# A change to a kernel

A Trainium2 kernel in Tile. Each change is traced through the code before it is run; then its result is given, and at the end why.

## The inputs

From the reference program:

~~~python
D_MODEL = 1024
BATCH = 1
SEQ = 512
DEPTH = 2
PLE_DIM = 256
N_MIXERS = 2
N_FOX_LAYERS = (DEPTH + 1) // 2
N_DIL_LAYERS = DEPTH // 2
FOX_HEADS = 16
FOX_HEAD_DIM = D_MODEL // FOX_HEADS
FOX_WIDTH = FOX_HEADS * FOX_HEAD_DIM
FOX_IN = 4 * FOX_WIDTH + FOX_HEADS
QUERY_BLOCK = 128
FORGET_BIAS_CENTER = 2.0
DIL_PATTERN = ((128, 1), (512, 4), (2048, 16))
DIL_GROUPS = len(DIL_PATTERN)
DIL_HEADS_PER_GROUP = 8
DIL_HEAD_DIM = D_MODEL // DIL_HEADS_PER_GROUP
DIL_HEADS = DIL_GROUPS * DIL_HEADS_PER_GROUP
DIL_QKV = DIL_HEADS * DIL_HEAD_DIM
DIL_WIDTH = DIL_HEADS_PER_GROUP * DIL_HEAD_DIM
DIL_IN = 3 * DIL_QKV + DIL_WIDTH
ALIBI_MAX_EXP = 8.0
RMS_EPS = 1e-6
kernel_name = "fox_dilated_hybrid_trunk"
_drawn_inputs = setup_inputs
def setup_inputs(seed: int = 0) -> dict:
    key = jax.random.key(seed)
    ks = jax.random.split(key, 14)
    f32 = jnp.float32
    nrm = lambda k, shape, fan_in: jax.random.normal(k, shape, f32) * fan_in ** -0.5
    return {
        "x": jax.random.normal(ks[0], (BATCH, SEQ, D_MODEL), f32),
        "p": jax.random.normal(ks[1], (DEPTH, BATCH, SEQ, PLE_DIM), f32),
        "fox_norm": 1.0 + 0.02 * jax.random.normal(ks[2], (N_FOX_LAYERS, D_MODEL), f32),
        "fox_w_in": nrm(ks[3], (N_FOX_LAYERS, D_MODEL, FOX_IN), D_MODEL),
        "fox_b_f": FORGET_BIAS_CENTER + 0.5 * jax.random.normal(ks[4], (N_FOX_LAYERS, FOX_HEADS), f32),
        "fox_w_out": nrm(ks[5], (N_FOX_LAYERS, FOX_WIDTH, D_MODEL), FOX_WIDTH),
        "dil_norm": 1.0 + 0.02 * jax.random.normal(ks[6], (N_DIL_LAYERS, D_MODEL), f32),
        "dil_w_in": nrm(ks[7], (N_DIL_LAYERS, D_MODEL, DIL_IN), D_MODEL),
        "dil_w_out": nrm(ks[8], (N_DIL_LAYERS, DIL_WIDTH, D_MODEL), DIL_WIDTH),
        "ple_w_up": nrm(ks[9], (DEPTH, PLE_DIM, D_MODEL), PLE_DIM),
        "ple_w_gate": nrm(ks[10], (DEPTH, D_MODEL, D_MODEL), D_MODEL),
        "final_norm": 1.0 + 0.02 * jax.random.normal(ks[11], (D_MODEL,), f32),
    }
def setup_inputs(seed=0):
    import zlib
    import numpy as np
    out = dict(_drawn_inputs(seed))
    spreads = {}
    factors = {'fox_norm': 7.237, 'dil_norm': 8.0, 'final_norm': 2.831}
    for name, (base, spread) in spreads.items():
        noise = np.random.default_rng([zlib.crc32(name.encode()), seed]).standard_normal(out[name].shape)
        drawn = base * np.exp(spread * noise) if base else spread * noise
        out[name] = __import__('jax').numpy.asarray(drawn.astype(out[name].dtype))
    for name, factor in factors.items():
        out[name] = (out[name] * factor).astype(out[name].dtype)
    return out
~~~

## The kernel

This version passes the check below. Parts that the changes do not touch are left out, as marked.

~~~python
from collections import deque
from contextlib import ExitStack
import concourse.bass as bass
import concourse.tile as tile
from concourse import mybir
from concourse._compat import with_exitstack
F32 = mybir.dt.float32
F32R = mybir.dt.float32r
I32 = mybir.dt.int32
AF = mybir.ActivationFunctionType
OP = mybir.AluOpType
PS = bass.MemoryType.PSUM
P, T, D, KT, NB = 128, 512, 1024, 8, 4
C = 512
BIG = 1e30
EPS = 1e-6
def f32(ap):
    return ap.bitcast(F32)
@with_exitstack
def trunk_kernel(ctx, tc, x, p, fox_norm, fox_w_in, fox_b_f, fox_w_out, dil_norm, dil_w_in,
                 dil_w_out, ple_w_up, ple_w_gate, final_norm, out):
    nc = tc.nc
    PE, ACT, DVE, POOL, SP = nc.tensor, nc.scalar, nc.vector, nc.gpsimd, nc.sync
    base = ctx.enter_context(tc.tile_pool(name="base", bufs=1))
    ps = ctx.enter_context(tc.tile_pool(name="ps", bufs=1, space=PS))
    dram = ctx.enter_context(tc.tile_pool(name="dram", bufs=1, space=bass.MemoryType.DRAM))
    uid = [0]
    def nm(s):
        uid[0] += 1
        return f"{s}_{uid[0]}"
    def bank(i):
        return ps.tile([P, 512], F32, tag=f"bank{i}", bufs=1, name=nm("ps"))
    class Stream:
        RAW, SPLIT, AHEAD, EARLY = 3, 5, 3, 1
        def __init__(self):
            self.items, self.raw, self.parts = [], {}, {}
            self.nd = self.ns = self.nu = 0
        def add(self, w, k0, nk, c0, cw, pad=0):
            self.items.append((w, k0, nk, c0, cw, pad))
            return len(self.items) - 1
        def _load(self, i):
            w, k0, nk, c0, cw, pad = self.items[i]
            t = base.tile([P, nk, pad or cw], F32, tag="wraw", bufs=self.RAW, name=nm("wraw"))
# ... lines 44 to 53 left out
        def _split(self, i):
            self._part(i, slice(None))
            self.raw.pop(i)
        def _part(self, i, k):
            t = self.raw[i]
            if i not in self.parts:
                self.parts[i] = tuple(base.tile(list(t.shape), F32R, tag=n, bufs=self.SPLIT, name=nm(n))
                                      for n in ("whi", "wlo"))
            hi, lo = self.parts[i]
            ACT.activation(hi[:, k], t[:, k], AF.Copy)
            DVE.tensor_tensor(lo[:, k], t[:, k], f32(hi)[:, k], OP.subtract)
        def first(self, k):
            self._part(0, slice(k, k + 1))
            if k == 1:
                self.raw.pop(0)
                self.ns = 1
        def pair(self, ia, ib, pool):
# ... lines 71 to 76 left out
            def split(src, n):
                hi = base.tile([P, KT, P], F32R, tag="whi", bufs=self.SPLIT, name=nm("whi"))
                lo = base.tile([P, KT, P], F32R, tag="wlo", bufs=self.SPLIT, name=nm("wlo"))
                ACT.activation(hi[:, :n], src, AF.Copy)
                DVE.tensor_tensor(lo[:, :n], src, f32(hi[:, :n]), OP.subtract)
                return [(hi[:, i:i + 4], lo[:, i:i + 4]) for i in range(0, n, 4)]
            a11, a12 = split(ra, KT)
            s1, s2 = (pool.tile([P, KT, P], F32, tag=f"ws{i}", bufs=1, name=nm("ws")) for i in range(2))
# ... lines 85 to 92 left out
        def quad(self, i0, pool):
# ... lines 94 to 98 left out
            def split(src):
                hi = base.tile([P, 4, 256], F32R, tag="whi", bufs=self.SPLIT, name=nm("whi"))
                lo = base.tile([P, 4, 256], F32R, tag="wlo", bufs=self.SPLIT, name=nm("wlo"))
                ACT.activation(hi, src, AF.Copy)
                DVE.tensor_tensor(lo, src, f32(hi), OP.subtract)
                return hi, lo
            def temp(i):
                return pool.tile([P, 4, 256], F32, tag=f"ws{i}", bufs=1, name=nm("ws"))
# ... lines 107 to 123 left out
        def prefetch(self, n):
            while self.nd < min(n, len(self.items)):
                self._load(self.nd)
                self.nd += 1
        def get(self, i):
            assert i == self.nu, (i, self.nu)
            self.nu += 1
            e = i + 1 + self.EARLY
            while self.ns < min(e, len(self.items)) and self.ns not in paired:
                self.prefetch(self.ns + 1)
                self._split(self.ns)
                self.ns += 1
            self.prefetch(i + 1 + self.AHEAD)
            return self.parts.pop(i)
# ... lines 138 to 140 left out
    def tok_granules(w, c0, nk=KT):
        return [ws.add(w, k, 2, c0, 512) for k in range(0, nk, 2)]
    def feat_granule(w, c0):
        return ws.add(w, 0, KT, c0, P)
# ... lines 145 to 153 left out
    g_fo = [tok_granules(fox_w_out[0], c * 512) for c in range(2)]
    g_g0 = [tok_granules(ple_w_gate[0], c * 512) for c in range(2)]
    g_up1 = [ws.add(ple_w_up[1], 0, 2, c * 512, 512) for c in range(2)]
    QUADS = ((0, 2), (1, 1), (1, 2))
    g_dv, g_dq, g_dk, g_dz = {}, {}, {}, {}
    z_after = {0: (0, 1), 2: (2, 3), 4: (4, 5), 7: (6, 7)}
    for hf in range(2):
# ... lines 161 to 179 left out
        def __init__(self):
            self.q, self.t, self.gens = deque(), 0, deque()
        def push(self, fn, lag=0):
            self.q.append((self.t + lag, fn))
        def tick(self, n=1.0):
            self.t += 1
            while self.q and self.q[0][0] <= self.t:
                self.q.popleft()[1]()
        def flush(self):
            while self.q:
                self.q.popleft()[1]()
    side = Side()
    chain = deque()
    def step(n=1):
        for _ in range(n):
            while chain:
                try:
                    next(chain[0])
                    break
                except StopIteration:
                    chain.popleft()
    def drive(main, steps=1, at={}):
        for i, _ in enumerate(main):
            side.tick()
            step(steps if isinstance(steps, int) else steps[i])
            if i in at:
                at[i]()
    def finish():
        while chain:
            step()
    tok = [0, 1, 2, 3]
    def token_rows(act, granules, lhs, evac, group=1, nk=KT, halves=False):
        tiles = [None] * NB
        assert not halves or group >= len(granules)
        ng = len(granules)
        for g0 in range(0, ng, group):
            parts = {}
            for b in range(NB):
                if tiles[b] is None:
                    tiles[b] = bank(tok[b])
                end = g0 + group >= ng
                cols = ((0, 256), (256, 512)) if halves and b == NB - 1 and end else ((0, 512),)
                for c0, c1 in cols:
                    for gi in range(g0, min(g0 + group, ng)):
                        if gi not in parts:
                            parts[gi] = ws.get(granules[gi])
                        wh, wl = parts[gi]
                        if gi == 0 and c0 > 0:
                            tiles[b] = rotate(tr)
                        o = tiles[b][:, c0:c1]
                        for kk in range(2):
                            k = 2 * gi + kk
                            xh, xl = lhs(act[0], k, b), lhs(act[1], k, b)
                            first, last = k == 0, k == nk - 1
                            PE.matmul(o, xh, wh[:, kk, c0:c1], start=first, stop=False)
                            PE.matmul(o, xh, wl[:, kk, c0:c1], start=False, stop=False)
                            PE.matmul(o, xl, wh[:, kk, c0:c1], start=False, stop=last)
                        if gi == ng - 1:
                            if len(cols) > 1:
                                evac(b, o, c0, c1)
                            else:
                                evac(b, o)
                        yield
    def blk(a, k, b):
        return a[:, k, b * P:(b + 1) * P]
    def residue(a, k, r):
        return a[:, k, :].rearrange("p (i r) -> p i r", r=4)[:, :, r]
    mm, tr = [0, 1], [4, 5]
    def rotate(banks):
        banks.append(banks.pop(0))
        return bank(banks[-1])
    def feature_rows(act, granule, evac):
        wh, wl = ws.get(granule)
        t = rotate(mm)
        for k in range(KT):
            xh, xl = act[0][:, k, :], act[1][:, k, :]
            PE.matmul(t, wh[:, k, :], xh, start=(k == 0), stop=False)
            PE.matmul(t, wh[:, k, :], xl, start=False, stop=False)
            PE.matmul(t, wl[:, k, :], xh, start=False, stop=(k == KT - 1))
            if k % 2 == 1:
                if k == KT - 1:
                    evac(t)
                yield
    def pair_rows(xb, ia, ib, pool, dst_a, dst_b):
        a11, a12, a22, s1, s2, s3, s4 = ws.pair(ia, ib, pool)
        b1, b2, b3, b4 = (rotate(mm)[:, :256] for _ in range(4))
        p1, u2, u4 = (pool.tile([P, 256], F32, tag=f"sum{i}", bufs=1, name=nm("sum")) for i in range(3))
        def product(o, a, b, first, last):
            for k in range(4):
                ah, al, bh, bl = a[0][:, k, :], a[1][:, k, :], b[0][:, k, :], b[1][:, k, :]
                PE.matmul(o, ah, bh, start=(first and k == 0), stop=False, skip_group_check=not first)
                PE.matmul(o, ah, bl, start=False, stop=False, skip_group_check=not first)
                PE.matmul(o, al, bh, start=False, stop=(last and k == 3), skip_group_check=not first)
        def add(dst, bank_, other):
            d, v = dst
            last["sum"] = DVE.tensor_tensor(d, v(bank_), v(other), OP.add)
        plain = lambda t: t
        product(b1, a11, xb["11"], True, True)
        ACT.activation(p1, b1, AF.Copy)
        yield
        product(b2, s2, xb["t2"], True, True)
        add((u2, plain), b2, p1)
        yield
        product(b4, s1, xb["t1"], True, True)
        add((u4, plain), b4, u2)
        yield
        product(b3, s3, xb["t3"], True, True)
        add(dst_b(1), b3, u4)
        yield
        product(b1, a12, xb["21"], False, True)
        d, v = dst_a(0)
        ACT.activation(d, v(b1), AF.Copy)
        yield
        product(b4, s4, xb["22"], False, True)
        add(dst_a(1), b4, u2)
        yield
        product(b3, a22, xb["t4"], False, True)
        add(dst_b(0), b3, u2)
        yield
    def quad_rows(xb, i0, pool, temps, v):
        combos = ws.quad(i0, pool)
        ready = deque()
        b1, b2, b3, b4 = (rotate(mm) for _ in range(4))
        p1, u2, u4 = temps
        def dst(cols, h):
            return v[:, 2 * h:2 * h + 2, 256 * cols:256 * cols + 256]
        def halves(t):
            return t.rearrange("p (r c) -> p r c", r=2)
        def product(o, n, first):
            while len(ready) < 5:
                c = next(combos, None)
                if c is None:
                    break
                ready.append(c)
            wh, wl = ready.popleft()
            for r in range(2):
                oo = o[:, r * 256:(r + 1) * 256]
                for k in range(4):
                    xh, xl = (a[:, k, :, r] for a in xb[n])
                    PE.matmul(oo, xh, wh[:, k, :], start=first and r == 0 and k == 0, stop=False,
                              skip_group_check=True)
                    PE.matmul(oo, xh, wl[:, k, :], start=False, stop=False, skip_group_check=True)
                    PE.matmul(oo, xl, wh[:, k, :], start=False, stop=(k == 3), skip_group_check=True)
        product(b1, "11", True)
        ACT.activation(p1, b1, AF.Copy)
        yield
        product(b2, "t2", True)
        DVE.tensor_tensor(u2, b2, p1, OP.add)
        yield
        product(b4, "t1", True)
        DVE.tensor_tensor(u4, b4, u2, OP.add)
        yield
        product(b3, "t3", True)
        DVE.tensor_tensor(dst(1, 1), halves(b3), halves(u4), OP.add)
        yield
        product(b1, "21", False)
        ACT.activation(dst(0, 0), halves(b1), AF.Copy)
        yield
        product(b3, "t4", False)
        DVE.tensor_tensor(dst(1, 0), halves(b3), halves(u2), OP.add)
        yield
        product(b4, "22", False)
        DVE.tensor_tensor(dst(0, 1), halves(b4), halves(u2), OP.add)
        yield
    last = {}
    def split_out(hi, lo, src):
        last["act"] = ACT.activation(hi, src, AF.Copy)
        DVE.tensor_tensor(lo, src, f32(hi), OP.subtract)
    ident = base.tile([P, P], F32, name="ident")
    def consts():
        POOL.memset(ident, 0.0)
        POOL.affine_select(out=ident, in_=ident, compare_op=OP.not_equal, fill=1.0, base=0,
                           pattern=[[-1, P]], channel_multiplier=1)
    def act_pair(name):
        hi = base.tile([P, KT, T], F32R, tag="acthi", bufs=2, name=nm(name))
        lo = base.tile([P, KT, T], F32R, tag="actlo", bufs=2, name=nm(name))
        return hi, lo
    def transpose_to(act, k0, b, src):
        t = rotate(tr)
        for i in range(4):
            PE.transpose(t[:, i * P:(i + 1) * P], src[:, i * P:(i + 1) * P], ident)
        tv = t.rearrange("p (k n) -> p k n", k=4)
        split_out(act[0][:, k0:k0 + 4, b * P:(b + 1) * P],
                  act[1][:, k0:k0 + 4, b * P:(b + 1) * P], tv)
    def load_gain(g, pool, name):
        t = pool.tile([P, D], F32, tag="gain", bufs=1, name=nm(name))
        SP.dma_start(t, bass.AP(tensor=g.tensor, offset=g.offset, ap=[[0, P], [1, D]]))
        return t
    def rstd_of(pool, ss):
        w = pool.tile([P, 5], F32, tag="rstd", bufs=4, name=nm("rstd"))
        ms, xh, y, t, part = (w[:, i:i + 1] for i in range(5))
        n = ss.shape[1]
        DVE.tensor_scalar(ms if n == 2 else part, ss[:, 0:1], ss[:, 1:2], EPS, OP.add, OP.add)
        if n == 3:
            DVE.tensor_tensor(ms, part, ss[:, 2:3], OP.add)
        DVE.tensor_scalar(y.bitcast(I32), ms.bitcast(I32), -0.5, 1597463007.0, OP.mult, OP.add)
        DVE.tensor_scalar(xh, ms, -0.5, None, OP.mult)
        for _ in range(3):
            DVE.scalar_tensor_tensor(t, y, xh, y, OP.mult, OP.mult)
            DVE.scalar_tensor_tensor(y, t, 1.5, y, OP.add, OP.mult)
        return y
    def square_sum(pool, src, acc):
        j = pool.tile([P, 512], F32, tag="junk", bufs=1, name=nm("junk"))
        ACT.activation(j[:, :src.shape[1]], src, AF.Square, scale=D ** -0.5, accum_out=acc)
    fox = ExitStack()
    vp = fox.enter_context(tc.tile_pool(name="foxv", bufs=1))
    xnT = act_pair("xnT")
    up_dram = [[dram.tile([P, D], F32, name=f"up{l}_dram{b}") for b in range(NB)] for l in range(2)]
    h_dram = [dram.tile([P, D], F32, name=f"h_dram{b}") for b in range(NB)]
    def load_p(L, pool):
        pin = pool.tile([P, NB, 256], F32, tag="pin", bufs=1, name=nm("pin"))
        SP.dma_start(pin, p[L, 0].rearrange("(b p) c -> p b c", p=P))
        return pin
    def p_columns(pool, pin, then=lambda k: None):
        pT = [pool.tile([P, 2, T], F32R, tag=f"pT{i}", bufs=1, name=nm("pT")) for i in range(2)]
        for k in range(2):
            t = rotate(tr)
            for b in range(NB):
                PE.transpose(t[:, b * P:(b + 1) * P], pin[:, b, k * P:(k + 1) * P], ident)
            split_out(pT[0][:, k, :], pT[1][:, k, :], t)
            then(k)
        return pT
    def up_rows(L, pool, pT, granules):
        for c in range(2):
            def evac(b, t):
                u = pool.tile([P, 512], F32, tag="upo", bufs=3, name=nm("upo"))
                ACT.activation(u, t, AF.Copy, scale=0.5)
                SP.dma_start(up_dram[L][b][:, c * 512:(c + 1) * 512], u)
            yield from token_rows(pT, [granules[c]], blk, evac, nk=2)
    with tc.tile_pool(name="start", bufs=1) as sp:
        consts()
        pin = sp.tile([P, NB, 256], F32, tag="pin", bufs=1, name=nm("pin"))
        def load_p0(k):
            SP.dma_start(pin[:, :, k * P:(k + 1) * P],
                         p[0, 0, :, k * P:(k + 1) * P].rearrange("(b p) c -> p b c", p=P))
        ws.before = [lambda: load_p0(0), lambda: load_p0(1)]
        ws.prefetch(1)
        x_in = base.tile([P, NB, D], F32, tag="qkh", bufs=1, name="x_in")
        xs = [x_in[:, b, :] for b in range(NB)]
        def load_x(b):
            SP.dma_start(xs[b], x[0, b * P:(b + 1) * P, :])
        load_x(0)
        ws.prefetch(2)
# ... lines 423 to 427 left out
        def start_block(b):
            ss = sp.tile([P, 2], F32, tag="ss", bufs=2, name=nm("ss"))
            for c in range(2):
                square_sum(sp, xs[b][:, c * 512:(c + 1) * 512], ss[:, c:c + 1])
            rstd = rstd_of(sp, ss)
            xn = sp.tile([P, D], F32, tag="xn", bufs=2, name=nm("xn"))
            DVE.scalar_tensor_tensor(xn, xs[b], rstd, gain, OP.mult, OP.mult)
            for c in range(2):
                side.push(lambda c=c: transpose_to(xnT, 4 * c, b, xn[:, c * 512:(c + 1) * 512]), 1)
        vs = vp.tile([P, NB, 16, 2, 64], F32R, name="vs")
        def v_evac(c):
            def f(b, t):
                hs = slice(8 * c, 8 * c + 8)
                split_out(vs[:, b, hs, 0, :], vs[:, b, hs, 1, :], t.rearrange("p (h d) -> p h d", d=64))
            return f
# ... lines 443 to 453 left out
    fp = fox.enter_context(tc.tile_pool(name="fox", bufs=1))
    wide = fp.tile([P, 512], F32, name="wide")
    DVE.memset(wide, 0.0)
    POOL.affine_select(out=wide[:, 384:512], in_=wide[:, 384:512], compare_op=OP.is_ge, fill=BIG,
                       base=0, pattern=[[-1, P]], channel_multiplier=1)
    qk = base.tile([P, 8, T], F32R, tag="qkh", bufs=1, name="qk")
# ... lines 460 to 465 left out
    PTN = 1408
    pth, ptl = (fp.tile([P, PTN], F32R, name=n) for n in ("pth", "ptl"))
    DVE.memset(f32(pth)[:, 896:1024], 0.0)
    DVE.memset(f32(ptl)[:, 896:1024], 0.0)
    bf = fp.tile([16, 1], F32, name="bf")
    ACT.dma_start(bf, fox_b_f.rearrange("o h -> h o"))
    cc = fp.tile([P, T], F32R, name="cc")
    def f_evac(t):
        with tc.tile_pool(name="gate", bufs=1) as gp:
            u, e, w, l = (gp.tile([16, T], F32, name=nm("f")) for _ in range(4))
# ... lines 476 to 503 left out
    def q_evac(t):
        for s in range(2):
            a, o = 64 * s, 64 * (1 - s)
            ACT.activation(q1[s][a:a + 64], t[a:a + 64], AF.Copy, scale=-0.125)
            DVE.scalar_tensor_tensor(q1[s][o:o + 64], t[a:a + 64], -0.125, f32(q1[s])[a:a + 64],
                                     OP.mult, OP.subtract)
            ACT.activation(q2[s][a:a + 64], t[a:a + 64], AF.Copy, scale=-0.125)
    def c_rows(i):
        for s in range(2):
            o = 64 * (1 - s)
            POOL.dma_start(k2[s][o:o + 2], cc.rearrange("(s p) n -> s p n", s=2)[:, 2 * i + s, :])
    def k_evac(t):
        for s in range(2):
            a, o = 64 * s, 64 * (1 - s)
            ACT.activation(k1[s][a:a + 64], t[a:a + 64], AF.Copy)
            DVE.tensor_tensor(k2[s][a:a + 64], t[a:a + 64], f32(k1[s])[a:a + 64], OP.subtract)
            ACT.activation(k1[s][o:o + 64], t[a:a + 64], AF.Copy)
    def silu2_evac(dst):
        def f(t):
            ACT.activation(dst, t, AF.Tanh, scale=0.5)
            DVE.scalar_tensor_tensor(dst, dst, 1.0, t, OP.add, OP.mult)
        return f
    ozT = act_pair("ozT")
    def fox_scores(st):
        st["p"] = []
        late = deque()
        def normalize(w, b, pr):
            DVE.reciprocal(w[:, 8 + b:9 + b], w[:, 4 + b:5 + b])
            DVE.tensor_scalar(pr, pr, w[:, 8 + b:9 + b], None, OP.mult)
        for s in range(2):
            pt = fp.tile([P, 1280], F32, tag="prob", bufs=2, name=nm("prob"))
            w = fp.tile([P, 12], F32, tag="fstat", bufs=4, name=nm("fstat"))
            st["p"].append(pt)
            off = 0
            for b in range(NB):
                n = (b + 1) * P
                t = bank(2 + b % 2)
                nn = max(n, 256)
                PE.matmul(t[:, :nn], q1[s][:, b * P:(b + 1) * P], k1[s][:, :nn], start=True, stop=False)
                PE.matmul(t[:, :nn], q2[s][:, b * P:(b + 1) * P], k2[s][:, :nn], start=False, stop=True)
                DVE.tensor_tensor_reduce(out=pt[:, off:off + n], in0=t[:, :n], in1=wide[:, 512 - n:],
                                         scale=1.0, scalar=3e38, op0=OP.add, op1=OP.min,
# ... lines 546 to 548 left out
                while len(late) > 1:
                    late.popleft()()
                late.append(lambda w=w, b=b, pr=pt[:, off:off + n]: normalize(w, b, pr))
                off += n
                if b > 0:
                    release()
                    yield
        while late:
            late.popleft()()
    PTO = (0, 512, 1152, 896)
    held = deque()
    def fox_values(i, st, sz):
        oz = fp.tile([P, T], F32, tag="oz", bufs=1, name=nm("oz"))
        def turn(s, grp, o):
            t = rotate(tr)
            n = 0
            for kb in grp:
                for qb in range(kb, NB):
                    c = qb * (qb + 1) // 2 * P + kb * P
                    PE.transpose(t[:, n:n + P], st["p"][s][:, c:c + P], ident)
                    n += P
            return lambda: split_out(pth[:, o:o + n], ptl[:, o:o + n], t[:, :n])
        def value(s):
            ot = bank(6 + s)
            for kb in range(NB):
                q0 = min(kb, 2) * P
                n = T - q0
                o = PTO[kb]
                v = vs[:, kb, 2 * i + s].rearrange("p a d -> p (a d)")
                PE.matmul(ot[:, q0:], v, pth[:, o:o + n], start=(kb == 0), stop=False)
                PE.matmul(ot[:, q0:], v, ptl[:, o:o + n], start=False, stop=(kb == NB - 1))
            low = fp.tile([64, T], F32, tag="olow", bufs=1, name=nm("olow"))
            ACT.activation(low, ot[64:128], AF.Copy)
            DVE.tensor_tensor(oz[64 * s:64 * s + 64], ot[:64], low, OP.add)
            if s == 1:
                DVE.scalar_tensor_tensor(oz, oz, 0.5, sz, OP.mult, OP.mult)
                split_out(ozT[0][:, i, :], ozT[1][:, i, :], oz)
        groups = ((0,), 0), ((1,), 512), ((3, 2), 1024)
        for _ in range(0):
            yield
        for grp, o in groups:
            turn(0, grp, o)()
            yield
        parts = turn(1, *groups[0])
        value(0)
        parts()
        yield
        for grp, o in groups[1:]:
            turn(1, grp, o)()
            yield
        for _ in range(1):
            yield
        held.append(lambda: value(1))
    def release():
        while held:
            held.popleft()()
    def last_value():
        release()
        yield
    c_rows(0)
    for i in range(8):
# ... lines 610 to 614 left out
        sz = fp.tile([P, T], F32, tag="sz", bufs=2, name=nm("sz"))
# ... lines 616 to 618 left out
    HT = 6
    def mid_layer(L, act, g_out, g_gate, resid, prev, g_next, done, halves=False, ready=None):
        env = {}
        def open_h():
            h = env["h"] = base.tile([P, NB, D], F32, tag="qkh", bufs=1, name=nm("h"))
            for b in range(NB):
                POOL.dma_start(h[:, b, :], resid(b))
        def open_mid():
            finish()
            prev.close()
            mp = env["pool"] = mid.enter_context(tc.tile_pool(name=f"mid{L}", bufs=1))
            env["up"] = mp.tile([P, NB, D], F32, name=nm("up"))
            env["hT"] = act_pair("hT")
            env["ss"] = mp.tile([P, NB, 3], F32, name=nm("ss"))
        def load_up():
            env["gain"] = load_gain(g_next, env["pool"], "gain")
            for b in range(NB):
                POOL.dma_start(env["up"][:, b, :], up_dram[L][b])
        def out_evac(c):
            def f(b, t):
                if "pool" not in env:
                    open_mid()
                h = env["h"][:, b, c * 512:(c + 1) * 512]
                DVE.tensor_tensor(h, t, h, OP.add)
                side.push(lambda: transpose_to(env["hT"], 4 * c, b, h), 2)
            return f
        drive(token_rows(act, g_out[0], blk, out_evac(0)), [1] * 11 + [100] + [1] * 4,
              at={HT: open_h, 11: ready or (lambda: None)})
        drive(token_rows(act, g_out[1], blk, out_evac(1)), at={3: load_up})
        mp, h, up, hT, ss = (env[n] for n in ("pool", "h", "up", "hT", "ss"))
        def gate_evac(c):
            def f(b, t, c0=0, c1=512):
                s = slice(c * 512 + c0, c * 512 + c1)
                th = mp.tile([P, 512], F32, tag="th", bufs=3, name=nm("th"))[:, :c1 - c0]
                ACT.activation(th, t, AF.Tanh, scale=0.5)
                DVE.scalar_tensor_tensor(th, th, 1.0, up[:, b, s], OP.add, OP.mult)
                DVE.tensor_tensor(h[:, b, s], h[:, b, s], th, OP.add)
                n = c + (c0 > 0)
                square_sum(mp, h[:, b, s], ss[:, b, n:n + 1])
                if halves and c == 0:
                    DVE.tensor_tensor(up[:, b, s], h[:, b, s], env["gain"][:, s], OP.mult)
                if s.stop == D:
                    done(b, mp, h, ss[:, b, :n + 1], env["gain"], up[:, b, :])
                elif halves and c == 1:
                    DVE.tensor_tensor(up[:, b, s], h[:, b, s], env["gain"][:, s], OP.mult)
            return f
        pin = load_p(1, mp) if L == 0 else None
        drive(token_rows(hT, g_gate[0], blk, gate_evac(0)))
        if L == 0:
            env["pT"] = p_columns(mp, pin)
        drive(token_rows(hT, g_gate[1], blk, gate_evac(1), group=4, halves=halves))
        return mp, env.get("pT")
    xn2T = []
    def to_dil(b, mp, h, ss, gain, hg):
        if b == 0:
            xn2T.append(act_pair("xn2T"))
        SP.dma_start(h_dram[b], h[:, b, :])
        rstd = rstd_of(mp, ss)
        xn = mp.tile([P, D], F32, tag="xn", bufs=2, name=nm("xn"))
        DVE.scalar_tensor_tensor(xn, h[:, b, :], rstd, gain, OP.mult, OP.mult)
        for c in range(2):
            side.push(lambda c=c: transpose_to(xn2T[0], 4 * c, b, xn[:, c * 512:(c + 1) * 512]), 10)
    mid = ExitStack()
    mp, pT1 = mid_layer(0, ozT, g_fo, g_g0, lambda b: x[0, b * P:(b + 1) * P, :], fox, dil_norm, to_dil)
    drive(up_rows(1, mp, pT1, g_up1))
    side.flush()
    mid.close()
    dil = ExitStack()
    dp = dil.enter_context(tc.tile_pool(name="dil", bufs=1))
    xT = xn2T[0]
    d0, d1, d2 = (dp.tile([P, n], F32, name=f"dist{i}") for i, n in enumerate((256, P, P)))
    POOL.iota(d0, pattern=[[-1, 256]], base=P, channel_multiplier=1, allow_small_or_imprecise_dtypes=True)
    POOL.affine_select(out=d0, in_=d0, compare_op=OP.is_ge, fill=BIG, base=P, pattern=[[-1, 256]],
                       channel_multiplier=1)
    POOL.affine_select(out=d0, in_=d0, compare_op=OP.is_ge, fill=BIG, base=0, pattern=[[1, 256]],
                       channel_multiplier=-1)
    POOL.iota(d1, pattern=[[-4, P]], base=0, channel_multiplier=4, allow_small_or_imprecise_dtypes=True)
    POOL.affine_select(out=d1, in_=d1, compare_op=OP.is_ge, fill=BIG, base=0, pattern=[[-1, P]],
                       channel_multiplier=1)
    POOL.memset(d2, BIG)
    for n in range(32):
        POOL.affine_select(out=d2, in_=d2, compare_op=OP.not_equal, fill=16.0 * n, base=-4 * n,
                           pattern=[[-1, P]], channel_multiplier=1)
    qk = base.tile([P, 8, T], F32, tag="qkh", bufs=1, name="qk2")
    slope = lambda g, j: 2.0 ** (-8.0 * (g * 8 + j + 1) / 24)
    scale = 128 ** -0.5
    def half_tokens(a, h):
        return a.rearrange("p k (i g r) -> p k g i r", g=2, r=2)[:, :, h]
    xb = {f"{i + 1}{h + 1}": [half_tokens(a[:, 4 * i:4 * i + 4, :], h) for a in xT]
          for i in range(2) for h in range(2)}
    comb = [a.rearrange("p k n -> p (k n)") for a in act_pair("comb")]
    for i in range(4):
        xb[f"t{i + 1}"] = [a[:, 1024 * i:1024 * (i + 1)].rearrange("p (k i r) -> p k i r", k=4, r=2) for a in comb]
    def natural(d):
        return lambda h: (d.rearrange("p (i g r) -> p g i r", g=2, r=2)[:, h],
                          lambda t: t.rearrange("p (i r) -> p i r", r=2))
    def by_residue(d):
        return lambda h: (d[:, 2 * h:2 * h + 2, :], lambda t: t.rearrange("p (i r) -> p r i", r=2))
    def combine_x():
        xf = dp.tile([P, 4, 4, 128, 2], F32, tag="ozf", bufs=1, name="xf")
        b11, b12, b21, b22 = (xf[:, i] for i in range(4))
        for n, d in (("11", b11), ("12", b12), ("22", b22), ("21", b21)):
            DVE.tensor_tensor(d, f32(xb[n][0]), f32(xb[n][1]), OP.add)
        DVE.tensor_tensor(b11, b12, b11, OP.subtract)
        DVE.tensor_tensor(b12, b22, b12, OP.subtract)
        DVE.tensor_tensor(b22, b22, b11, OP.subtract)
        DVE.tensor_tensor(b21, b21, b22, OP.subtract)
        for n, d in (("t1", b11), ("t2", b22), ("t3", b12), ("t4", b21)):
            split_out(xb[n][0], xb[n][1], d)
    def dil_scores(j, st):
        bias0 = dp.tile([P, 256], F32, tag="bias0", bufs=1, name=nm("bias0"))
        bias1 = dp.tile([P, 256], F32, tag="bias1", bufs=1, name=nm("bias1"))
        DVE.tensor_scalar(bias0, d0, -slope(0, j) / scale, None, OP.mult)
        DVE.tensor_scalar(bias1[:, :P], d1, -slope(1, j) / scale, None, OP.mult)
        DVE.tensor_scalar(bias1[:, P:], d2, -slope(2, j) / scale, None, OP.mult)
        p0 = dp.tile([P, NB, 256], F32, tag="p0", bufs=1, name=nm("p0"))
        p1 = dp.tile([P, NB, 256], F32, tag="p1", bufs=1, name=nm("p1"))
        own = dp.tile([P, 8, 2], F32, tag="own", bufs=2, name=nm("own"))
        oth = dp.tile([P, 8, 2], F32, tag="oth", bufs=2, name=nm("oth"))
        st.update(p0=p0, p1=p1, own=own, oth=oth)
        q, k = st["q"], st["k"]
        for h in range(2):
            t = bank((3, 5 if j == 7 else 6)[h])
            for b in (2 * h, 2 * h + 1):
                c0 = P if b == 0 else 0
                o = (b % 2) * 256
                PE.matmul(t[:, o + c0:o + 256], q[0][:, b * P:(b + 1) * P],
                          k[0][:, max(b - 1, 0) * P:(b + 1) * P], start=True, stop=True)
            for b in (2 * h, 2 * h + 1):
                c0 = P if b == 0 else 0
                o = (b % 2) * 256
                DVE.tensor_tensor_reduce(out=p0[:, b, c0:], in0=t[:, o + c0:o + 256], in1=bias0[:, c0:],
                                         scale=-scale, scalar=3e38, op0=OP.add, op1=OP.min,
                                         accum_out=own[:, b, 0:1])
                ACT.activation(p0[:, b, c0:], p0[:, b, c0:], AF.Exp, scale=-1.0,
                               bias=own[:, b, 0:1], accum_out=own[:, b, 1:2])
            yield
        for h in range(2):
            t = bank((3, 5 if j == 7 else 6)[h])
            for r in (2 * h, 2 * h + 1):
                for g in (1, 2):
                    o = (r % 2) * 256 + (g - 1) * P
                    PE.matmul(t[:, o:o + P], q[g][:, r, :], k[g][:, r, :], start=True, stop=True)
            for r in (2 * h, 2 * h + 1):
                o = (r % 2) * 256
                DVE.tensor_tensor_reduce(out=p1[:, r, :], in0=t[:, o:o + 256], in1=bias1,
                                         scale=-scale, scalar=3e38, op0=OP.add, op1=OP.min,
                                         accum_out=own[:, 4 + r, 0:1])
                ACT.activation(p1[:, r, :], p1[:, r, :], AF.Exp, scale=-1.0,
                               bias=own[:, 4 + r, 0:1], accum_out=own[:, 4 + r, 1:2])
            yield
        da = dram.tile([T, 2], F32, tag="sta", bufs=2, name=nm("sta"))
        db = dram.tile([T, 2], F32, tag="stb", bufs=2, name=nm("stb"))
        SP.dma_start(da.rearrange("(b p) s -> p b s", p=P), own[:, 0:4, :])
        SP.dma_start(db.rearrange("(i r) s -> i r s", r=4), own[:, 4:8, :])
        SP.dma_start(oth[:, 4:8, :], da.rearrange("(i r) s -> i r s", r=4))
        SP.dma_start(oth[:, 0:4, :], db.rearrange("(b p) s -> p b s", p=P))
    LAG = 4
    def dil_values(j, st):
        for _ in range(6):
            yield
        own, oth, p0, p1, v = st["own"], st["oth"], st["p0"], st["p1"], st["v"]
        jc = (j % 4) * P
        w = dp.tile([P, 4, 8], F32, tag="alpha", bufs=2, name=nm("alpha"))
        DVE.tensor_tensor(w[:, 2, :], own[:, :, 0], oth[:, :, 0], OP.min)
        DVE.tensor_tensor(w[:, 0, :], w[:, 2, :], own[:, :, 0], OP.subtract)
        DVE.tensor_tensor(w[:, 1, :], w[:, 2, :], oth[:, :, 0], OP.subtract)
        ACT.activation(w[:, 0:2, :], w[:, 0:2, :], AF.Exp)
        DVE.tensor_tensor(w[:, 2, :], w[:, 0, :], own[:, :, 1], OP.mult)
        DVE.tensor_tensor(w[:, 3, :], w[:, 1, :], oth[:, :, 1], OP.mult)
        DVE.tensor_tensor(w[:, 2, :], w[:, 2, :], w[:, 3, :], OP.add)
        DVE.reciprocal(w[:, 3, :], w[:, 2, :])
        DVE.tensor_tensor(w[:, 0, :], w[:, 0, :], w[:, 3, :], OP.mult)
        for b in range(NB):
            c0 = P if b == 0 else 0
            DVE.tensor_scalar(p0[:, b, c0:], p0[:, b, c0:], w[:, 0, b:b + 1], None, OP.mult)
            ACT.activation(p1[:, b, :], p1[:, b, :], AF.Copy, scale=w[:, 0, 4 + b:5 + b])
            if b % 1 == 1 - 1 and b < NB - 1:
                yield
        for _ in range(1 if j < 7 else 4):
            yield
        pt0 = dp.tile([P, 7, P], F32, tag="pt0", bufs=1, name=nm("pt0"))
        pt1 = dp.tile([P, 8, P], F32, tag="pt1", bufs=1, name=nm("pt1"))
        for pp, pt, lo in ((p0, pt0, 1), (p1, pt1, 0)):
            for h in range(2):
                t = rotate(tr)
                first = lo if h == 0 else 0
                for n in range(first, 4):
                    m = 4 * h + n
                    PE.transpose(t[:, n * P:(n + 1) * P], pp[:, m // 2, (m % 2) * P:(m % 2 + 1) * P], ident)
                src = t[:, first * P:].rearrange("p (n q) -> p n q", q=P)
                if h == 0 or pp is p1:
                    ACT.activation(pt[:, 4 * h + first - lo:4 * h + 4 - lo, :], src, AF.Copy)
                else:
                    DVE.tensor_copy(pt[:, 4 * h + first - lo:4 * h + 4 - lo, :], src)
                yield
        o0, o1 = bank(6), bank(7)
        for b in range(NB):
            cs = slice(b * P, (b + 1) * P)
            if b > 0:
                PE.matmul(o0[:, cs], v[0][:, b - 1, jc:jc + P], pt0[:, 2 * b - 1, :], start=True, stop=False)
            PE.matmul(o0[:, cs], v[0][:, b, jc:jc + P], pt0[:, 2 * b, :], start=(b == 0), stop=True)
        yield
        for r in range(NB):
            cs = slice(r * P, (r + 1) * P)
            for g in (1, 2):
                PE.matmul(o1[:, cs], v[g][:, r, jc:jc + P], pt1[:, 2 * r + g - 1, :],
                          start=(g == 1), stop=(g == 2))
        while j not in gates:
            yield
        sz = gates[j]
        u = ozf[:, j, :]
        ACT.activation(u.rearrange("p (i r) -> p r i", r=4), o1.rearrange("p (r i) -> p r i", r=4), AF.Copy)
        DVE.tensor_tensor(u, o0, u, OP.add)
        DVE.scalar_tensor_tensor(u, u, 0.5, sz, OP.mult, OP.mult)
        yield
    def gate_rows(ja, jb):
        z = [dp.tile([P, T], F32, tag="sz", bufs=2, name=nm("sz")) for _ in range(2)]
        yield from pair_rows(xb, g_dz[ja], g_dz[jb], dp, *(natural(d) for d in z))
        def silu(j, d):
            th = ozf[:, j, :]
            ACT.activation(th, d, AF.Tanh, scale=0.5)
            with tc.issue_after(last["sum"].ins):
                DVE.scalar_tensor_tensor(d, th, 1.0, d, OP.add, OP.mult)
            gates[j] = d
        late = jb < 6
        side.push(lambda: silu(ja, z[0]), 4 * late)
        side.push(lambda: silu(jb, z[1]), 7 * late)
        if not late:
            side.flush()
    gates = {}
    mm[:], tr[:], tok[:] = [0, 1, 2, 4], [5, 3], [0, 1, 2, 4]
    for hf in range(2):
        v = [dp.tile([P, NB, 512], F32, tag=f"v{g}", bufs=1, name=nm("v"))
             for g in range(3)]
        for g in range(3):
            def dv_evac(b, t, g=g, v=v):
                if b % 2:
                    ACT.activation(v[g][:, b, :], t, AF.Copy)
                else:
                    DVE.tensor_copy(v[g][:, b, :], t)
            if hf == 0 and g == QUADS[0][1]:
                combine_x()
                ozf = dp.tile([P, 8, T], F32, tag="ozf", bufs=1, name="ozf")
            if (hf, g) in QUADS:
                drive(quad_rows(xb, g_dv[hf, g][0], dp, [ozf[:, n, :] for n in (5, 6, 7)], v[g]))
            else:
                drive(token_rows(xT, g_dv[hf, g], blk if g == 0 else residue, dv_evac))
        for j in range(4 * hf, 4 * hf + 4):
            st = {"q": [], "k": [], "v": v}
            for g in range(3):
                views = []
                for n, nme in enumerate("qk"):
                    d = qk[:, 2 * g + n, :]
                    if g:
                        d = d.rearrange("p (r i) -> p r i", r=4)
                    st[nme].append(d)
                    views.append(by_residue(d) if g else natural(d))
                drive(pair_rows(xb, g_dq[j, g], g_dk[j, g], dp, *views))
            if j < 7:
                finish()
                chain.extend((dil_scores(j, st), dil_values(j, st)))
            else:
                chain.appendleft(dil_scores(j, st))
                chain.append(dil_values(j, st))
            if j in z_after:
                drive(gate_rows(*z_after[j]), (0,) + (1,) * 6)
    def to_out(b, mp, h, ss, gain, hg):
        rstd = rstd_of(mp, ss)
        o = mp.tile([P, D], F32, tag="o", bufs=2, name=nm("o"))
        dst = out[0, b * P:(b + 1) * P, :]
        if b == NB - 1:
            ACT.activation(o[:, :512], hg[:, :512], AF.Copy, scale=rstd)
            DVE.scalar_tensor_tensor(o[:, 768:], h[:, b, 768:], rstd, gain[:, 768:], OP.mult, OP.mult)
            DVE.tensor_scalar(o[:, 512:768], hg[:, 512:768], rstd, None, OP.mult)
            SP.dma_start(dst[:, 512:], o[:, 512:])
            ACT.dma_start(dst[:, :512], o[:, :512])
        else:
            ACT.activation(o[:, :512], hg[:, :512], AF.Copy, scale=rstd)
            DVE.scalar_tensor_tensor(o[:, 512:], h[:, b, 512:], rstd, gain[:, 512:], OP.mult, OP.mult)
            SP.dma_start(dst, o)
    ozT2 = act_pair("ozT2")
    tr[:] = [5, 3]
    def split_oz(ks):
        for k in ks:
            split_out(ozT2[0][:, k, :], ozT2[1][:, k, :], ozf[:, k, :])
    split_oz(range(6))
    mid = ExitStack()
    mid_layer(1, ozT2, g_do, g_g1, lambda b: h_dram[b], dil, final_norm, to_out, halves=True,
              ready=lambda: split_oz((6, 7)))
    side.flush()
    mid.close()
_INS = ['x', 'p', 'fox_norm', 'fox_w_in', 'fox_b_f', 'fox_w_out', 'dil_norm', 'dil_w_in', 'dil_w_out',
        'ple_w_up', 'ple_w_gate', 'final_norm']
_OUTS = [((1, 512, 1024), 'float32')]
def kernel(**inputs):
# ... lines 915 to 921 left out
    for name in _INS:
        a = _np.ascontiguousarray(inputs[name])
        arrays[f"in_{name}_dram"] = a
        args.append(nc.dram_tensor(f"in_{name}_dram", a.shape, _mybir.dt.from_np(a.dtype), kind="ExternalInput").ap())
    for i, (shape, dtype) in enumerate(_OUTS):
        dt = _mybir.dt.from_np(_np.dtype(dtype))
        args.append(nc.dram_tensor(f"out_{i}_dram", shape, dt, kind="ExternalOutput").ap())
# ... lines 929 to 931 left out
    got = tuple(r.results[0][f"out_{i}_dram"] for i in range(len(_OUTS)))
    return got[0]
~~~

## The check

Each version is built for the chip and then run in the instruction-level simulator with its race detector on. The run must end, and the outputs must be finite and agree with the reference within bounds. A version can fail by a data race, a semaphore race, a deadlock, NaN or inf, wrong values, a read of memory that it has not written, or a refusal by the build. The simulator fills memory that was never written with NaN and refuses most reads of bytes that still belong to an earlier tile. Tile gives a tile its slot at its first write; tiles of one tag take their slots in the order in which the code first writes them, while other ready work may be reordered; a deadlock over slots is found when the kernel is built.

## Change 1, to the kernel above

~~~diff
--- before.py
+++ after.py
@@ -242,8 +242,10 @@
                         yield
     def blk(a, k, b):
         return a[:, k, b * P:(b + 1) * P]
-    def residue(a, k, r):
-        return a[:, k, :].rearrange("p (i r) -> p i r", r=4)[:, :, r]
+    def natural_blk(a, k, b):
+        return a[:, k, :].rearrange("p (r i) -> p r i", r=4)[:, :, 32 * b:32 * b + 32]
+    def rows(t):
+        return t.rearrange("(i r) d -> r i d", r=4)
     mm, tr = [0, 1], [4, 5]
     def rotate(banks):
         banks.append(banks.pop(0))
@@ -315,7 +317,7 @@
             for r in range(2):
                 oo = o[:, r * 256:(r + 1) * 256]
                 for k in range(4):
-                    xh, xl = (a[:, k, :, r] for a in xb[n])
+                    xh, xl = (a[:, k, r * P:(r + 1) * P] for a in xb[n])
                     PE.matmul(oo, xh, wh[:, k, :], start=first and r == 0 and k == 0, stop=False,
                               skip_group_check=True)
                     PE.matmul(oo, xh, wl[:, k, :], start=False, stop=False, skip_group_check=True)
@@ -388,7 +390,7 @@
     h_dram = [dram.tile([P, D], F32, name=f"h_dram{b}") for b in range(NB)]
     def load_p(L, pool):
         pin = pool.tile([P, NB, 256], F32, tag="pin", bufs=1, name=nm("pin"))
-        SP.dma_start(pin, p[L, 0].rearrange("(b p) c -> p b c", p=P))
+        SP.dma_start(pin, p[L, 0].rearrange("(p b) c -> p b c", p=P))
         return pin
     def p_columns(pool, pin, then=lambda k: None):
         pT = [pool.tile([P, 2, T], F32R, tag=f"pT{i}", bufs=1, name=nm("pT")) for i in range(2)]
@@ -411,7 +413,7 @@
         pin = sp.tile([P, NB, 256], F32, tag="pin", bufs=1, name=nm("pin"))
         def load_p0(k):
             SP.dma_start(pin[:, :, k * P:(k + 1) * P],
-                         p[0, 0, :, k * P:(k + 1) * P].rearrange("(b p) c -> p b c", p=P))
+                         p[0, 0, :, k * P:(k + 1) * P].rearrange("(p b) c -> p b c", p=P))
         ws.before = [lambda: load_p0(0), lambda: load_p0(1)]
         ws.prefetch(1)
         x_in = base.tile([P, NB, D], F32, tag="qkh", bufs=1, name="x_in")
@@ -559,6 +561,7 @@
     held = deque()
     def fox_values(i, st, sz):
         oz = fp.tile([P, T], F32, tag="oz", bufs=1, name=nm("oz"))
+        ozr = fp.tile([P, T], F32, tag="ozr", bufs=1, name=nm("ozr"))
         def turn(s, grp, o):
             t = rotate(tr)
             n = 0
@@ -581,8 +584,10 @@
             ACT.activation(low, ot[64:128], AF.Copy)
             DVE.tensor_tensor(oz[64 * s:64 * s + 64], ot[:64], low, OP.add)
             if s == 1:
-                DVE.scalar_tensor_tensor(oz, oz, 0.5, sz, OP.mult, OP.mult)
-                split_out(ozT[0][:, i, :], ozT[1][:, i, :], oz)
+                DVE.scalar_tensor_tensor(ozr.rearrange("p (r i) -> p i r", r=4),
+                                         oz.rearrange("p (i r) -> p i r", r=4), 0.5,
+                                         sz.rearrange("p (i r) -> p i r", r=4), OP.mult, OP.mult)
+                split_out(ozT[0][:, i, :], ozT[1][:, i, :], ozr)
         groups = ((0,), 0), ((1,), 512), ((3, 2), 1024)
         for _ in range(0):
             yield
@@ -679,7 +684,7 @@
         for c in range(2):
             side.push(lambda c=c: transpose_to(xn2T[0], 4 * c, b, xn[:, c * 512:(c + 1) * 512]), 10)
     mid = ExitStack()
-    mp, pT1 = mid_layer(0, ozT, g_fo, g_g0, lambda b: x[0, b * P:(b + 1) * P, :], fox, dil_norm, to_dil)
+    mp, pT1 = mid_layer(0, ozT, g_fo, g_g0, lambda b: rows(x[0])[b], fox, dil_norm, to_dil)
     drive(up_rows(1, mp, pT1, g_up1))
     side.flush()
     mid.close()
@@ -687,11 +692,14 @@
     dp = dil.enter_context(tc.tile_pool(name="dil", bufs=1))
     xT = xn2T[0]
     d0, d1, d2 = (dp.tile([P, n], F32, name=f"dist{i}") for i, n in enumerate((256, P, P)))
-    POOL.iota(d0, pattern=[[-1, 256]], base=P, channel_multiplier=1, allow_small_or_imprecise_dtypes=True)
-    POOL.affine_select(out=d0, in_=d0, compare_op=OP.is_ge, fill=BIG, base=P, pattern=[[-1, 256]],
-                       channel_multiplier=1)
-    POOL.affine_select(out=d0, in_=d0, compare_op=OP.is_ge, fill=BIG, base=0, pattern=[[1, 256]],
-                       channel_multiplier=-1)
+    for r in range(4):
+        d = d0[32 * r:32 * r + 32]
+        cols = [[-P, 2], [-1, 4], [-4, 32]]
+        POOL.iota(d, pattern=cols, base=P + r, channel_multiplier=4, allow_small_or_imprecise_dtypes=True)
+        POOL.affine_select(out=d, in_=d, compare_op=OP.is_ge, fill=BIG, base=P + r, pattern=cols,
+                           channel_multiplier=4)
+        POOL.affine_select(out=d, in_=d, compare_op=OP.is_ge, fill=BIG, base=-r,
+                           pattern=[[P, 2], [1, 4], [4, 32]], channel_multiplier=-4)
     POOL.iota(d1, pattern=[[-4, P]], base=0, channel_multiplier=4, allow_small_or_imprecise_dtypes=True)
     POOL.affine_select(out=d1, in_=d1, compare_op=OP.is_ge, fill=BIG, base=0, pattern=[[-1, P]],
                        channel_multiplier=1)
@@ -702,20 +710,18 @@
     qk = base.tile([P, 8, T], F32, tag="qkh", bufs=1, name="qk2")
     slope = lambda g, j: 2.0 ** (-8.0 * (g * 8 + j + 1) / 24)
     scale = 128 ** -0.5
-    def half_tokens(a, h):
-        return a.rearrange("p k (i g r) -> p k g i r", g=2, r=2)[:, :, h]
-    xb = {f"{i + 1}{h + 1}": [half_tokens(a[:, 4 * i:4 * i + 4, :], h) for a in xT]
+    xb = {f"{i + 1}{h + 1}": [a[:, 4 * i:4 * i + 4, 256 * h:256 * h + 256] for a in xT]
           for i in range(2) for h in range(2)}
     comb = [a.rearrange("p k n -> p (k n)") for a in act_pair("comb")]
     for i in range(4):
-        xb[f"t{i + 1}"] = [a[:, 1024 * i:1024 * (i + 1)].rearrange("p (k i r) -> p k i r", k=4, r=2) for a in comb]
-    def natural(d):
-        return lambda h: (d.rearrange("p (i g r) -> p g i r", g=2, r=2)[:, h],
-                          lambda t: t.rearrange("p (i r) -> p i r", r=2))
+        xb[f"t{i + 1}"] = [a[:, 1024 * i:1024 * (i + 1)].rearrange("p (k n) -> p k n", k=4) for a in comb]
+    def by_block(d):
+        return lambda h: (d.rearrange("p (b r i) -> p r b i", b=4, r=4)[:, 2 * h:2 * h + 2],
+                          lambda t: t.rearrange("p (r b i) -> p r b i", r=2, b=4))
     def by_residue(d):
-        return lambda h: (d[:, 2 * h:2 * h + 2, :], lambda t: t.rearrange("p (i r) -> p r i", r=2))
+        return lambda h: (d[:, 256 * h:256 * h + 256], lambda t: t)
     def combine_x():
-        xf = dp.tile([P, 4, 4, 128, 2], F32, tag="ozf", bufs=1, name="xf")
+        xf = dp.tile([P, 4, 4, 256], F32, tag="ozf", bufs=1, name="xf")
         b11, b12, b21, b22 = (xf[:, i] for i in range(4))
         for n, d in (("11", b11), ("12", b12), ("22", b22), ("21", b21)):
             DVE.tensor_tensor(d, f32(xb[n][0]), f32(xb[n][1]), OP.add)
@@ -767,12 +773,12 @@
                 ACT.activation(p1[:, r, :], p1[:, r, :], AF.Exp, scale=-1.0,
                                bias=own[:, 4 + r, 0:1], accum_out=own[:, 4 + r, 1:2])
             yield
-        da = dram.tile([T, 2], F32, tag="sta", bufs=2, name=nm("sta"))
-        db = dram.tile([T, 2], F32, tag="stb", bufs=2, name=nm("stb"))
-        SP.dma_start(da.rearrange("(b p) s -> p b s", p=P), own[:, 0:4, :])
-        SP.dma_start(db.rearrange("(i r) s -> i r s", r=4), own[:, 4:8, :])
-        SP.dma_start(oth[:, 4:8, :], da.rearrange("(i r) s -> i r s", r=4))
-        SP.dma_start(oth[:, 0:4, :], db.rearrange("(b p) s -> p b s", p=P))
+        for n in range(4):
+            q = slice(32 * n, 32 * n + 32)
+            SP.dma_start(oth[q, 4:8, :].rearrange("p r s -> r p s"),
+                         own.rearrange("(r p) c s -> r p c s", r=4)[:, :, n, :])
+            SP.dma_start(oth[q, 0:4, :].rearrange("p b s -> b p s"),
+                         own.rearrange("(b p) c s -> b p c s", b=4)[:, :, 4 + n, :])
     LAG = 4
     def dil_values(j, st):
         for _ in range(6):
@@ -828,13 +834,14 @@
             yield
         sz = gates[j]
         u = ozf[:, j, :]
-        ACT.activation(u.rearrange("p (i r) -> p r i", r=4), o1.rearrange("p (r i) -> p r i", r=4), AF.Copy)
-        DVE.tensor_tensor(u, o0, u, OP.add)
+        ACT.activation(u, o1, AF.Copy)
+        by_r = u.rearrange("p (r b i) -> p r b i", r=4, b=4)
+        DVE.tensor_tensor(by_r, o0.rearrange("p (b r i) -> p r b i", r=4, b=4), by_r, OP.add)
         DVE.scalar_tensor_tensor(u, u, 0.5, sz, OP.mult, OP.mult)
         yield
     def gate_rows(ja, jb):
         z = [dp.tile([P, T], F32, tag="sz", bufs=2, name=nm("sz")) for _ in range(2)]
-        yield from pair_rows(xb, g_dz[ja], g_dz[jb], dp, *(natural(d) for d in z))
+        yield from pair_rows(xb, g_dz[ja], g_dz[jb], dp, *(by_residue(d) for d in z))
         def silu(j, d):
             th = ozf[:, j, :]
             ACT.activation(th, d, AF.Tanh, scale=0.5)
@@ -863,7 +870,7 @@
             if (hf, g) in QUADS:
                 drive(quad_rows(xb, g_dv[hf, g][0], dp, [ozf[:, n, :] for n in (5, 6, 7)], v[g]))
             else:
-                drive(token_rows(xT, g_dv[hf, g], blk if g == 0 else residue, dv_evac))
+                drive(token_rows(xT, g_dv[hf, g], natural_blk if g == 0 else blk, dv_evac))
         for j in range(4 * hf, 4 * hf + 4):
             st = {"q": [], "k": [], "v": v}
             for g in range(3):
@@ -873,7 +880,7 @@
                     if g:
                         d = d.rearrange("p (r i) -> p r i", r=4)
                     st[nme].append(d)
-                    views.append(by_residue(d) if g else natural(d))
+                    views.append(by_residue(qk[:, 2 * g + n, :]) if g else by_block(d))
                 drive(pair_rows(xb, g_dq[j, g], g_dk[j, g], dp, *views))
             if j < 7:
                 finish()
@@ -886,7 +893,7 @@
     def to_out(b, mp, h, ss, gain, hg):
         rstd = rstd_of(mp, ss)
         o = mp.tile([P, D], F32, tag="o", bufs=2, name=nm("o"))
-        dst = out[0, b * P:(b + 1) * P, :]
+        dst = rows(out[0])[b]
         if b == NB - 1:
             ACT.activation(o[:, :512], hg[:, :512], AF.Copy, scale=rstd)
             DVE.scalar_tensor_tensor(o[:, 768:], h[:, b, 768:], rstd, gain[:, 768:], OP.mult, OP.mult)
~~~

### Trace

**1. The diff, hunk by hunk.**
- `residue` goes; `natural_blk` (a three-axis lhs view) and `rows` (a DRAM row view) are added.
- `quad_rows` takes `a[:, k, r * P:(r + 1) * P]`.
- `load_p` and `load_p0` read `p` as `"(p b) c -> p b c"`.
- `fox_values` gains `ozr`, [128, 512] F32, tag `ozr`, one slot; `ozT` is filled from it.
- `mid_layer(0, ...)` reads `rows(x[0])[b]`.
- `d0` is built in four groups of 32 partitions.
- `xb`, `comb` and `xf` use contiguous halves; `natural` becomes `by_block`; `by_residue` becomes a plain slice.
- `dil_scores` drops DRAM tags `sta` and `stb`; eight SBUF-to-SBUF DMAs go from `own` to `oth`.
- `dil_values` permutes `o0` instead of `o1`; `gate_rows` uses `by_residue`.
- `dv`, q/k views and the output rows follow.

**2. Token order through layer 0.** Does every operand agree on position r*128+i = token 4i+r? `ozr.rearrange("p (r i) -> p i r", r=4)` receives `oz` in (i r): token 5 (i=1, r=1) goes to column 129. `rows(x[0])[b]` gives token 4i+b at partition i of block b. `pin` at block b, partition i holds row 4i+b. At b=0, i=0 this is token 0; at b=2, i=7 token 30; at b=3, i=127 token 511. Attention output, residual and `up` therefore agree, and `h_dram` keeps this order. The layer 1 `up` uses the same `load_p`, and `dst = rows(out[0])[b]` undoes the order at the end.

**3. `ozr` lifetime.** Who writes it before `split_out(..., ozr)` reads it? The `DVE.scalar_tensor_tensor` directly above covers all 4*128 columns. The next pair of heads reuses one slot, and Tile orders that write behind the ACT and DVE reads. Growth is 2 KiB per partition; the pool total cannot be formed from the printed lines.

**4. Halves and products.** `a[:, 4 * i:4 * i + 4, 256 * h:256 * h + 256]` is [128, 4, 256], residues 2h and 2h+1. The old view kept i, then r; the old `by_residue` transposed on evacuation. The new bank already has (r i), so `d[:, 256 * h:...]` with `lambda t: t` agrees. In `quad_rows`, r=0 takes columns 0:128 of the half and r=1 takes 128:256, landing through `v[:, 2 * h:2 * h + 2, ...]`. `xf` has 4*4*256 = 4096 elements, the size of `ozf`, and `comb` chunks are 4*256 = 1024. All match.

**5. Group 0 blocks.** `by_block` writes d as (b r i), i of 32: bank column (r, b, i') goes to b*128 + r*32 + i', token 128b+4i'+r. At h=1, r=1, b=3, i'=31 the column is 511, token 511. `natural_blk` at b=3 takes columns 96:128 of each residue, so V's partition is r*32+i' too. Scores, `pt0` keys and V share one order inside a block. The evacuation views have three free axes; `combine_x` already gave the vector engine three free axes.

**6. `d0`.** Is the mask right in the new order? Partition 32r+i' evaluates, counting channels from the slice start, P + r + 4i' - 128*blk - r_k - 4i_k. At r=0, i'=0 and column 0 that is 128; at r=3, i'=31, last column, 128+127-255 = 0. The first select keeps non-negative distances, the second evaluates key offset minus query offset. Both equal the old predicates after permutation. Whether a sliced operand restarts its channel count is not stated by the Trainium skill; this stays a small risk.

**7. Output merge.** `ACT.activation(u, o1, AF.Copy)` copies residue order directly. `o0` is read (b r i) as p r b i with 4*4*32 = 512 elements, added to `by_r` of the same shape. `z` is in residue order through `by_residue`, so the gate matches.

**8. The statistics exchange, intended indices.** For n=0, `oth[0:32, 4:8]` should hold the group 0 statistics of tokens 4i+r with i<32: block 0, partition 32r+p, column 0. `own.rearrange("(r p) c s -> r p c s", r=4)[:, :, n, :]` names those. For n=3, the second DMA names `own[32b+p, 7]` for `oth[96+p, b]`. As index algebra both are right, and the DRAM bounce is no longer needed.

**9. Are those patterns legal for a DMA on SBUF?** With an `own` row of 8*2 = 16 elements, the source pattern is dim 0: 32 rows, count 4; dim 1: one row, count 32; dim 2: 1, count 2. The destination `oth[q, 4:8, :].rearrange("p r s -> r p s")` is dim 0: 2 elements, count 4; dim 1: one row, count 32; dim 2: 1, count 2. So the destination's leading axis is not the partition axis, and the source walks partitions in both dim 0 and dim 1.

The Trainium skill's DMA page says the descriptor generator takes the partition from dim 0 only and applies later steps inside that partition's row; such a blocked view builds but mis-addresses, while the plain transposed form is refused by the compiler (NCC_IBIR661/662). The destination here is such a transposition: `"p r s -> r p s"` puts a free axis first.

**10. Could existing lines excuse it?** `c_rows` uses `cc.rearrange("(s p) n -> s p n", s=2)[:, 2 * i + s, :]`, but its index removes p, leaving one leading axis stepping 64 partitions. The removed DMAs had `own` and `oth` partition-first, with the reordering on the DRAM side. The new lines therefore use a form nothing else in the printed code uses. The shape-register exemption on that page does not appear here.

**11. If the build let it through.** By the same-partition reading, source p=1 of n=0 would start 16 elements further along the same partition, past `own`'s row, and p=31 would be 496 elements further. Those bytes belong to other tiles or to nothing. If the simulator used flat indexing instead, the numbers would be right.

**12. Waits lost with the DRAM tiles.** Tile tracks `own` writes before the DMAs and `oth` before `w[:, 2, :]`. Both have two slots, as before, so no order disappears.

**13. Weighing.** Token permutations close consistently. The eight DMAs are reached for every j, on every schedule, and their destination view is the refused transposed form, with a source that also steps partitions in a later axis. Refusal at build comes ahead of any run. The weaker alternatives are misplaced statistics or foreign bytes in `oth`, and a pass if patterns are taken as flat. The forecast is a refusal by the build.

Verdict before the run: the build refuses it (chance of passing: 36 in 100).

### Result

The version was refused by the build.

~~~text
AssertionError: matmul: the stationary operand (lhsT) lowers to [[4096, 128], [128, 4], [1, 32]], which must be a [K, M] pattern with exactly one free dimension (got 3 dims including the partition dim); slice or rearrange lhsT so its free dims merge (the compiler back end: "RHS AP can only have one free dimension")
  line 937, in kernel: trunk_kernel(tc, *args)
  line 873, in trunk_kernel: drive(token_rows(xT, g_dv[hf, g], natural_blk if g == 0 else blk, dv_evac))
  line 202, in drive: for i, _ in enumerate(main):
  line 234, in token_rows: PE.matmul(o, xh, wh[:, kk, c0:c1], start=first, stop=False)
~~~

## Trying a fix

The message refuses the lhsT of `PE.matmul(o, xh, wh[:, kk, c0:c1], ...)`. There 4096 is the `acthi` partition step, 8 * 512, and its 128 is K; [128, 4] and [1, 32] are the r and i axes of `natural_blk`. Residue runs of 32 columns lie 128 apart, so the axes cannot merge. That new helper is the fault. Group 0 still needs V's partition at r*32+i. With `blk`, residue b arrives whole in PSUM, and four 32-partition evacuations can place rows 32n onward at partitions 32b of block n. This costs no second copy of `xT`. The statistics DMAs also use views beyond the encoding: trace step 9 names partitions stepped outside dim 0. One DMA per 32-partition run keeps the direct exchange.

~~~diff
--- before.py
+++ after.py
@@ -243,6 +243,4 @@
     def blk(a, k, b):
         return a[:, k, b * P:(b + 1) * P]
-    def natural_blk(a, k, b):
-        return a[:, k, :].rearrange("p (r i) -> p r i", r=4)[:, :, 32 * b:32 * b + 32]
     def rows(t):
         return t.rearrange("(i r) d -> r i d", r=4)
@@ -776,8 +774,8 @@
         for n in range(4):
             q = slice(32 * n, 32 * n + 32)
-            SP.dma_start(oth[q, 4:8, :].rearrange("p r s -> r p s"),
-                         own.rearrange("(r p) c s -> r p c s", r=4)[:, :, n, :])
-            SP.dma_start(oth[q, 0:4, :].rearrange("p b s -> b p s"),
-                         own.rearrange("(b p) c s -> b p c s", b=4)[:, :, 4 + n, :])
+            for m in range(4):
+                src = own[32 * m:32 * m + 32]
+                SP.dma_start(oth[q, 4 + m, :], src[:, n, :])
+                SP.dma_start(oth[q, m, :], src[:, 4 + n, :])
     LAG = 4
     def dil_values(j, st):
@@ -861,8 +859,11 @@
         for g in range(3):
             def dv_evac(b, t, g=g, v=v):
-                if b % 2:
-                    ACT.activation(v[g][:, b, :], t, AF.Copy)
-                else:
-                    DVE.tensor_copy(v[g][:, b, :], t)
+                moves = [(v[g][:, b, :], t)] if g else [
+                    (v[g][32 * b:32 * b + 32, n, :], t[32 * n:32 * n + 32]) for n in range(NB)]
+                for d, s in moves:
+                    if b % 2:
+                        ACT.activation(d, s, AF.Copy)
+                    else:
+                        DVE.tensor_copy(d, s)
             if hf == 0 and g == QUADS[0][1]:
                 combine_x()
@@ -871,5 +872,5 @@
                 drive(quad_rows(xb, g_dv[hf, g][0], dp, [ozf[:, n, :] for n in (5, 6, 7)], v[g]))
             else:
-                drive(token_rows(xT, g_dv[hf, g], natural_blk if g == 0 else blk, dv_evac))
+                drive(token_rows(xT, g_dv[hf, g], blk, dv_evac))
         for j in range(4 * hf, 4 * hf + 4):
             st = {"q": [], "k": [], "v": v}
~~~

Every group 0 stationary operand is now 128 contiguous columns, and the four copies put token 128n+4i+b at partition 32b+i of block n, the order of K and `pt0`. Both moved operands start at multiples of 32. The exchange becomes 32 small DMAs per head, each with partitions in dim 0 alone. Remaining risks are the space for `ozr`, the three-axis `d0` patterns on a sliced operand, and scheduling; a pass is somewhat likelier than not. Chance of passing: 66 in 100.

The patched version passed the check.

The pass confirms that residue-order operands with four quadrant evacuations cure the refusal. The patched version was not run on a chip. It keeps the token order and the direct exchange, but gives up one evacuation per group 0 block for four, and eight statistics DMAs per head for 32. No run tested the DMA hunk alone, so whether the original eight would have been refused or mis-addressed stays unproven.

## Why change 1 failed

The rule comes from the build's message: a stationary operand is a [K, M] pattern whose free dimensions merge into exactly one. Before the change, `residue` had a single free axis of step 4 and `blk` one of step 1, so every lhsT that `token_rows` took from them met it. A block that gathers a run from each of four residues has no such single step.

On a chip. The build refuses this version, so no program exists and nothing reaches a chip.

The trace in hindsight. The forecast outcome was right but was reached by a wrong cause: steps 9 and 13 blamed the `own`/`oth` DMAs, while the refusal came from the V matmul. Step 5 decided it and fell short: it followed the token order of `natural_blk` ("V's partition is r*32+i' too") and counted free axes for the evacuation views, but not for the lhsT.

Step 13 is false in saying that the eight DMAs "are reached for every j, on every schedule": the build stopped earlier, at the matmul. The runs do not settle whether those DMAs would be refused, since the patched version replaces them. The `d0` doubt of step 6 and the uncounted pool total of step 3 are settled for the check: the patched version keeps those lines and passes.

To carry over. When a change gives a matmul's stationary operand a new rearranged slice, write out its [step, count] list and check that the free axes merge into one, besides checking that the element order is right.
